# A change to a kernel

A Trainium2 kernel in raw Bass. Each change is traced through the code before it is run; then its result is given, and at the end why.

## The inputs

From the reference program:

~~~python
D_MODEL = 1024
BATCH = 1
SEQ = 512
DEPTH = 2
MLA_HEADS = 8
MLA_NOPE_DIM = 128
MLA_ROPE_DIM = 64
MLA_V_DIM = 128
MLA_Q_RANK = 384
MLA_KV_RANK = 256
ROPE_THETA = 10000.0
SWA_Q_HEADS = 16
SWA_KV_HEADS = 4
SWA_HEAD_DIM = 64
WINDOW = 128
REL_BUCKETS = 32
REL_MAX_DIST = 128
D_FF = 4 * D_MODEL
BLOCK = 128
LN_EPS = 1e-5
RMS_EPS = 1e-6
DEPTH_2 = 1
CHUNK = 64
Q_BLOCK = 128
EPS = 1e-6
MLSTM_HEADS = 4
MLSTM_HD = D_MODEL // MLSTM_HEADS
MLSTM_W = MLSTM_HEADS * MLSTM_HD
CONV_K = 4
DIFF_HEADS = 8
DIFF_HD = D_MODEL // (2 * DIFF_HEADS)
DIFF_W = DIFF_HEADS * 2 * DIFF_HD
RET_HEADS = 4
RET_HD = D_MODEL // RET_HEADS
RET_W = RET_HEADS * RET_HD
FFN_HIDDEN = -(-8 * D_MODEL // (3 * 256)) * 256
IN_SIZES = (MLSTM_W, MLSTM_W, MLSTM_W, MLSTM_W, MLSTM_HEADS, MLSTM_HEADS,
            DIFF_W, DIFF_W, DIFF_W,
            RET_W, RET_W, RET_W, RET_W,
            3 * D_MODEL)
N_IN = sum(IN_SIZES)
_drawn_inputs = setup_inputs
def setup_inputs(seed=0):
    out = dict(first_inputs(seed))
    for name, value in second_inputs(seed + 1).items():
        if name != "x":
            out[name + "_2"] = value
    return out
def setup_inputs(seed=0):
    import zlib
    import numpy as np
    out = dict(_drawn_inputs(seed))
    spreads = {}
    factors = {'mla_g_q': 8.0,
     'mla_g_kv': 8.0,
     'swa_sinks': 8.0,
     'rel_bias': 2.801,
     'diff_lambda_2': 4.661}
    for name, (base, spread) in spreads.items():
        noise = np.random.default_rng([zlib.crc32(name.encode()), seed]).standard_normal(out[name].shape)
        drawn = base * np.exp(spread * noise) if base else spread * noise
        out[name] = __import__('jax').numpy.asarray(drawn.astype(out[name].dtype))
    for name, factor in factors.items():
        out[name] = (out[name] * factor).astype(out[name].dtype)
    return out
~~~

## The kernel

This version passes the check below. Parts that the changes do not touch are left out, as marked.

~~~python
import numpy as np
from contextlib import ExitStack
P = 128
S = 512
T = S // P
D = 1024
KD = D // P
CH = 2048
MLA_HEADS, NOPE, ROPE, VDIM, QR, KVR = 8, 128, 64, 128, 384, 256
SWA_KV, SWA_DH, WINDOW, BUCKETS = 4, 64, 128, 32
SWA_G = 4
D_FF = 4 * D
FFN = 2816
FT = FFN // P
ALPHA = 4 ** 0.25
LN_EPS, RMS_EPS = 1e-5, 1e-6
MLA_SCALE = (NOPE + ROPE) ** -0.5
BIG = float(2.0 ** 100)
DIFF_SCALE = 64 ** -0.5
# ... lines 20 to 26 stand in the diff
    ("swa", 6, 9, 4, 32, 1, 5),
    ("ot", 0, 1, 2, 2, 0, 0),
# ... lines 29 to 43 left out
BASE, _at = {}, [0] * 6
for _name, *_n in PLAN:
    BASE[_name] = tuple(_at)
    _at = [a + b for a, b in zip(_at, _n)]
CHUNKS = _at[0]
def constants():
    f = np.float32
    i, j = np.arange(P)[:, None], np.arange(P)[None, :]
    half = ROPE // 2
# ... lines 53 to 92 left out
    def then(self, engine, instruction):
        self.k += 1
        instruction.then_inc(self.sem, 1)
        engine.wait_ge(self.sem, self.value())
def build(nc, a, out):
# ... lines 98 to 101 left out
    ds = bass.ds
    ctx = ExitStack()
    def sb(name, shape, dt=F32):
        return ctx.enter_context(nc.sbuf_tensor(name, shape, dt))
    def sem(name):
        return ctx.enter_context(nc.semaphore(name))
    X = sb("X", [P, T, D])
    Y = sb("Y", [P, T, D])
    XH, XL = sb("XH", [P, KD, S], F32R), sb("XL", [P, KD, S], F32R)
    YH, YL = sb("YH", [P, KD, S], F32R), sb("YL", [P, KD, S], F32R)
    RAW = [sb(f"RAW{s}", [P, CH]) for s in range(2)]
    WH = [sb(f"WH{s}", [P, CH], F32R) for s in range(2)]
    WL = [sb(f"WL{s}", [P, CH], F32R) for s in range(2)]
    GB = sb("GB", [P, 2, D])
    ident, identR = sb("ident", [P, P]), sb("identR", [P, P], F32R)
# ... lines 117 to 119 left out
    vec = sb("vec", [P, 112])
    st = sb("st", [P, 256])
    xtmp = sb("xtmp", [P, 2, S])
    ar = sb("ar", [P, 10240])
    scr = nc.dram_tensor("toeplitz", (16, P, 3 * P), F32, kind="Internal").ap()
    A = [ctx.enter_context(nc.psum_tensor(f"A{t}", [P, S], F32)) for t in range(4)]
    B = [ctx.enter_context(nc.psum_tensor(f"B{m}", [P, S], F32)) for m in range(2)]
    C = [ctx.enter_context(nc.psum_tensor(f"C{m}", [P, S], F32)) for m in range(2)]
    def cut(at, *shape):
        n = int(np.prod(shape))
        assert at + n <= 10240
        v = ar[:, at:at + n]
        if len(shape) == 2:
            v = v.rearrange("p (a b) -> p a b", a=shape[0])
        if len(shape) == 3:
            v = v.rearrange("p (a b c) -> p a b c", a=shape[0], b=shape[1])
        return v
    def grid(t, k, n, at=0):
        return t[:, at:at + k * n].rearrange("p (k n) -> p k n", k=k)
    def f32(ap):
        return ap.bitcast(F32)
    def tok(t):
        return slice(t * P, (t + 1) * P)
    def ln_b(n):
        return 8 * n
    NG0, NG2, GQ, GKV, SUBLN, CONV = 24, 32, 40, 43, 45, 48
# ... lines 146 to 148 left out
    hi_ready, lo_ready = sem("hi_ready"), sem("lo_ready")
    chunk_done = sem("chunk_done")
    tok_done = sem("tok_done")
    feat_done = sem("feat_done")
    a_free = [sem(f"a_free{t}") for t in range(4)]
    b_free = [sem(f"b_free{m}") for m in range(2)]
    c_free = [sem(f"c_free{m}") for m in range(2)]
# ... lines 156 to 162 left out
    def s_(name):
        if name not in stage_sems:
            stage_sems[name] = sem(name)
        return stage_sems[name]
# ... lines 167 to 175 left out
    def mlp_tile(name, n):
        return (0 if name == "mlp0" else 32) + n
# ... lines 178 to 187 stand in the diff
            return B[t], b_free[t], rb // 2 + 2, 3
        u = n0 + t - 2
        return C[u % 2], c_free[u % 2], u // 2, 2
    def head_out(name, m):
        u = BASE[name][3] + 2 + m
# ... lines 193 to 199 stand in the diff
    def eight_banks(a, b, c):
        four = [(A[t], a_free[t], a) for t in range(4)]
        rest = [(B[m], b_free[m], b // 2) for m in range(2)] + [(C[m], c_free[m], (c + 1 - m) // 2) for m in range(2)]
        return four + rest
    def banks_of(name):
        _, ra, rb, n0, _, _ = BASE[name]
# ... lines 206 to 208 left out
        _, ra, _, n0, _, _ = BASE[phase]
# ... lines 210 to 218 left out
    def wait_tok(e, t, g, c):
        if t < 3:
            e.wait_ge(tok_done, 3 * g + t + 1)
        else:
            e.wait_ge(chunk_done, c + 1)
    def wait_feat(e, m, f, c):
        if m == 0:
            e.wait_ge(feat_done, f + 1)
        else:
            e.wait_ge(chunk_done, c + 1)
# ... lines 229 to 242 stand in the diff
    G_I, G_F, G_T, G_L = cut(0, S), cut(512, S), cut(1024, S), cut(1536, S)
    G_B, G_U, G_EM, G_0, G_M = cut(2048, S), cut(2560, S), cut(3072, S), cut(3584, S), cut(9232, S)
    L_Q, L_K, L_V, L_A = cut(0, 2, S), cut(1024, 2, S), cut(2048, T, 258), cut(3080, T, S)
# ... lines 246 to 251 left out
    DIFF_STEPS, HEADS = 32, 8
# ... lines 253 to 257 left out
    W_MAX, W_NEG, W_SUM, W_ES, W_DEN, W_INV, NEGSINK, LAM = 100, 108, 116, 124, 132, 140, 148, 164
    NEGHALF, EPSILON, LN_EPSILON = 168, 172, 248
    U_COL, EM_COL, H_DEN, H_INV, H_SS, H_R, SLOPE = 192, 208, 224, 228, 232, 236, 240
    def stat(at, n=1):
        return st[:, at:at + n]
# ... lines 263 to 265 left out
    def _(sp):
# ... lines 267 to 278 left out
        def load_tokens(c0, w, halves=2):
# ... lines 280 to 291 left out
        w_in = rows(a["mla_w_in"][0])
        for kh in range(2):
            load_x(2 * kh)
# ... lines 295 to 306 stand in the diff
        w_uk = a["mla_w_uk"][0].rearrange("(k p) h v -> p k (h v)", p=P)
# ... lines 308 to 320 stand in the diff
        load_mlp(BASE["mlp0"][0], a["mlp_w_up"][0], a["mlp_w_down"][0])
        c0, w_kv, w_q = BASE["swa"][0], rows(a["kv_w_shared"]), rows(a["swa_w_q"][0])
        for j, src in enumerate((w_kv[:, :, 0:256], w_q[:, :, 0:256], w_kv[:, :, 256:512],
# ... lines 324 to 328 left out
        OFF = dict(mq=0, mk=D, mv=2 * D, mo=3 * D, gate_if=4 * D, dq=4 * D + 8, dk=5 * D + 8, dv=6 * D + 8,
                   rq=7 * D + 8, rk=8 * D + 8, rv=9 * D + 8, rg=10 * D + 8, gates=11 * D + 8)
        c0 = BASE["if"][0]
# ... lines 332 to 343 left out
        def load_mix(c0, n, w_o):
            for h in range(2):
                for kh in range(2):
                    c = c0 + 4 * h + kh
                    at = OFF["gates"] + n * D + 512 * h
# ... lines 349 to 357 left out
        c0 = BASE["diff"][0]
# ... lines 359 to 363 left out
        for n in range(2):
            c, at = c0 + HEADS + n, OFF["gates"] + D + 256 * n
            load(c, slot(c), (grid(RAW[slot(c)], 8, 256), w[:, :, at:at + 256]))
        c0, w_o = BASE["mix2"][0], rows(a["w_diff_out_2"][0])
        for n, (src, at) in enumerate(((w_o, 0), (w, OFF["gates"] + D + 512), (w_o, 512))):
# ... lines 369 to 372 left out
        c0, w_up, w_down = BASE["ffn"][0], rows(a["w_ffn_in_2"][0]), rows(a["w_ffn_out_2"][0])
# ... lines 374 to 392 left out
    def _(pe):
        def mm(dst, l, r, first, last):
            return nc.tensor.matmul(dst, l, r, start=first, stop=last)
        def mm3(dst, lh, ll, rh, rl, first, last):
            mm(dst, lh, rh, first, False)
            mm(dst, lh, rl, False, False)
            return mm(dst, ll, rh, False, last)
        def tokens(c, s, xh, xl, k0, nk, n, rnd, first=True, last=True, ready=None):
            pe.wait_ge(lo_ready, c + 1)
            wh, wl = grid(WH[s], nk, n), grid(WL[s], nk, n)
            for t in range(T):
                if first:
                    pe.wait_ge(a_free[t], rnd)
                for j in range(nk):
                    k = k0 + j
                    if ready and t == 0:
                        ready(k)
                    m = mm3(A[t][:, 0:n], xh[:, k, tok(t)], xl[:, k, tok(t)], wh[:, j, :], wl[:, j, :],
                            first and j == 0, last and j == nk - 1)
                if t == T - 1:
                    m.then_inc(chunk_done, 1)
                elif last:
                    m.then_inc(tok_done, 1)
        def tokens_half(c0, h, r0, xh, xl, ready=None):
            for kh in range(2):
                c = c0 + 2 * h + kh
                tokens(c, slot(c), xh, xl, 4 * kh, 4, 512, r0 + h, kh == 0, kh == 1, ready)
        def tokens_full(c0, r0, xh, xl, ready=None):
# ... lines 421 to 485 left out
        def features(c, s, xh, xl, use):
            pe.wait_ge(lo_ready, c + 1)
            wh, wl = grid(WH[s], KD, 256), grid(WL[s], KD, 256)
# ... lines 489 to 499 left out
        def transposed_tiles(name, src, done):
# ... lines 501 to 503 left out
            for t, k in order:
                bank, free, n = banks[k]
# ... lines 506 to 519 left out
        transposed_tiles("xt", X, lambda t: (x_in[t], 16))
# ... lines 521 to 530 stand in the diff
                for j in range(4):
# ... lines 532 to 594 stand in the diff
                mm(A[banks[h]][:, 0:n], M_QN[z][:, h, tok(q)], M_KN[z][:, h, 0:n], True, False)
                mm(A[banks[h]][:, n - P:n], identR[:], causalR[:], False, False)
            for h in range(2):
                rows = slice(64 * h, 64 * h + 64)
                mm(A[banks[h]][:, 0:n], M_QR[z][rows, tok(q)], M_KR[rows, 0:n], False, True).then_inc(s_("pair_s"), 1)
        def pair_weights(j):
            q = j % T
            for h in range(2):
                u = n0 + 2 * j + h
                pe.wait_ge(c_free[u % 2], u // 2)
                pe.wait_ge(s_("pair_p"), 2 * j + h + 1)
                for k in range(q + 1):
                    r = nc.tensor.transpose(C[u % 2][:, tok(k)], M_P[j % 2][:, h, tok(k)], ident[:])
                r.then_inc(s_("pair_t"), 1)
# ... lines 609 to 615 stand in the diff
                pe.wait_ge(c_free[u % 2], u // 2 + 1)
# ... lines 617 to 623 stand in the diff
            for u in (2 * x, 2 * x + 1):
                pair_unit(1, u)
        for j in range(PAIR_STEPS):
# ... lines 627 to 645 stand in the diff
            def down(i, h):
# ... lines 647 to 665 left out
        c0, ra, rb, n0, _, _ = BASE["swa"]
# ... lines 667 to 670 left out
        def query_part(p):
            g, m, half = 1 + p // 4, p // 2 % 2, p % 2
            c = c0 + 2 + g
            wh, wl = grid(WH[slot(c)], KD, 256), grid(WL[slot(c)], KD, 256)
# ... lines 675 to 684 left out
        def block_scores(j):
            g, n, bank = j // T, j % T, 2 * (j % 2)
# ... lines 687 to 741 left out
        c0, _, rb, n0, _, _ = BASE["if"]
# ... lines 743 to 778 left out
        c0, ra, rb, n0, _, _ = BASE["ml"]
# ... lines 780 to 818 left out
        c0, ra, rb, n0, _, _ = BASE["ret"]
# ... lines 820 to 835 left out
        c0, ra, rb, n0, _, _ = BASE["diff"]
# ... lines 837 to 928 left out
        c0, ra, _, n0, _, _ = BASE["mix2"]
# ... lines 930 to 935 left out
        for kh in range(2):
            tokens(c0 + 2 + kh, slot(c0 + 2 + kh), XH, XL, 4 * kh, 4, 512, ra + 1, kh == 0, kh == 1)
        for kh in range(2):
# ... lines 939 to 944 left out
        c, ra, rb, _, _, _ = BASE["ffn"]
        use, done = rb // 2, 0
        for n, tiles in enumerate((8, 8, 6)):
# ... lines 948 to 954 left out
            for h in range(2 if n < 2 else 1):
                for kh in range(2):
                    nk = min(4, tiles - 4 * kh)
# ... lines 958 to 961 left out
        for t, kh in ((0, 0), (1, 0), (0, 1), (1, 1), (2, 0), (2, 1), (3, 0), (3, 1)):
            nk = (4, 2)[kh]
            wh, wl = grid(WH[slot(c + kh)], nk, 512), grid(WL[slot(c + kh)], nk, 512)
# ... lines 965 to 976 left out
    def _(act):
        def split(c, per=0, i=0, more=None):
            if c >= CHUNKS:
                return
            s = slot(c)
            act.wait_ge(raw_in[s], 16 * (c // 2 + 1) + i * (16 * (per // 2)))
            if more is not None:
                act.wait_ge(raw_more[s], more)
            if c >= 2:
                act.wait_ge(chunk_done, c - 1 + i * per)
            n = columns(c)
            nc.scalar.activation(WH[s][:, 0:n], RAW[s][:, 0:n], ACT.Copy).then_inc(hi_ready, 1)
        def copy(dst, src, scale=1.0):
            return nc.scalar.activation(dst, src, ACT.Copy, scale=scale)
        def hi_transposed(name, dst):
            for k, (bank, _, _) in enumerate(banks_of(name)):
                act.wait_ge(turned, turn(name, k + 1))
                copy(dst[:, k, :], bank[:]).then_inc(turned_hi, 1)
        def hi_half(name, half, pairs, g=None, b=None):
            for p in pairs:
                act.wait_ge(turned, turn(name, 4 * half + p + 1))
                bank = edge_bank(name, half, p)[0]
# ... lines 999 to 1006 left out
        copy(identR[:], ident[:]).then_inc(masks_done, 1)
# ... lines 1008 to 1014 stand in the diff
                wait(t)
                nc.scalar.activation(C_N[:, t, at:at + width], A[t][:, 0:width], ACT.Square, scale=width ** -0.5,
                                     accum_out=stat(SS + 4 * n + t)).then_inc(s_("in_ss"), 1)
            for t in range(T):
                act.wait_ge(s_("in_r"), 4 * n + t + 1)
# ... lines 1020 to 1044 stand in the diff
            for h in range(2):
                if j >= 2:
# ... lines 1047 to 1050 left out
        def pair_weights(j):
            u, n = n0 + 2 * j, (j % T + 1) * P
            act.wait_ge(s_("pair_t"), 2 * j + 1)
            copy(M_PT[:, 0, 0:n], C[u % 2][:, 0:n]).then_inc(c_free[u % 2], 1)
        def pair_hi(j):
            i, q = j // T, j % T
            act.wait_ge(s_("pair_o"), j + 1)
# ... lines 1058 to 1082 stand in the diff
                split(c + 1)
        def deviation(name, t):
            act.wait_ge(norm_stats, norm(name, t + 1))
            nc.scalar.activation(stat(RS + t), stat(MV + 2 * t + 1), ACT.Sqrt, bias=stat(LN_EPSILON)).then_inc(norm_root, 1)
        def scaled(name, t):
            act.wait_ge(norm_inverse, norm(name, t + 1))
            copy(Y[:, t, :], Y[:, t, :], stat(RS + t)).then_inc(norm_scaled, 1)
# ... lines 1090 to 1125 left out
        c0, _, _, _, g0, f0 = BASE["swa"]
# ... lines 1127 to 1194 left out
        nc.scalar.activation(G_L, G_T, ACT.Exp, scale=-1.0).then_inc(s_("if_e"), 1)
# ... lines 1196 to 1198 left out
        c0, ra, rb, n0, g0, f0 = BASE["ml"]
        def head_rms(name, i, inv):
            for t in range(T):
                bank, free, n, per = head_bank(name, t)
# ... lines 1203 to 1205 left out
                else:
                    act.wait_ge(s_(name + "_o"), T * i + t + 1)
                    copy(L_H[:, t, :], bank[:, 0:256]).then_inc(free, 1)
# ... lines 1209 to 1211 left out
        def head_hi(name, i):
            for m in range(2):
                act.wait_ge(s_(name + "_t"), 2 * i + m + 1)
                copy(YH[:, ds(i * 2 + m, 1), :].rearrange("p a n -> p (a n)"), head_out(name, m)[0][:]).then_inc(s_(name + "_hi"), 1)
        def head_tokens(i, func):
            for t in range(T):
                if t < 3:
                    act.wait_ge(tok_done, 3 * g0 + t + 1 + i * 3)
                else:
                    act.wait_ge(chunk_done, c0 + 4 + i * 4)
                copy(L_V[:, t, 0:256], A[t][:, 0:256])
# ... lines 1223 to 1229 stand in the diff
        def before_conv(i, j):
            for m in range(2):
                if m == 0:
                    act.wait_ge(feat_done, f0 + j + 1 + i * 2)
                else:
                    act.wait_ge(chunk_done, c0 + j + 1 + i * 4)
                copy(L_PRE[:, m, 3:3 + S], B[m][:]).then_inc(b_free[m], 1)
# ... lines 1237 to 1262 left out
        nc.scalar.activation(G_EM, G_EM, ACT.Exp, scale=-1.0).then_inc(s_("if_g"), 1)
# ... lines 1264 to 1281 left out
        c0, ra, rb, n0, g0, f0 = BASE["ret"]
# ... lines 1283 to 1310 left out
        c0, _, _, _, g0, _ = BASE["dv"]
# ... lines 1312 to 1320 left out
        c0, ra, rb, n0, _, f0 = BASE["diff"]
# ... lines 1322 to 1381 left out
        c0, ra, _, _, g0, _ = BASE["mix2"]
# ... lines 1383 to 1395 left out
        c0, ra, _, _, g0, _ = BASE["wout"]
# ... lines 1397 to 1424 left out
        c, ra, rb, _, _, f0 = BASE["ffn"]
# ... lines 1426 to 1443 left out
        for h in range(2):
            for t in range(T):
                act.wait_ge(a_free[t], ra + 5 + h)
                nc.scalar.activation(SQUARES[:, t, 512 * h:512 * h + 512], Y[:, t, 512 * h:512 * h + 512], ACT.Square,
                                     scale=D ** -0.5, accum_out=stat(SS + 4 * h + t)).then_inc(s_("fin_ss"), 1)
# ... lines 1449 to 1453 left out
    def _(dve):
        step = Tally(dve_step)
        tt, stt, ts = nc.vector.tensor_tensor, nc.vector.scalar_tensor_tensor, nc.vector.tensor_scalar
        def then(x):
            step.then(dve, x)
        def split(c, per=0, i=0):
            if c >= CHUNKS:
                return
            s = slot(c)
            dve.wait_ge(hi_ready, c + 1 + i * per)
            n = columns(c)
            tt(WL[s][:, 0:n], RAW[s][:, 0:n], f32(WH[s][:, 0:n]), ALU.subtract).then_inc(lo_ready, 1)
        def lo_transposed(name, hi, lo):
            for k, (bank, free, _) in enumerate(banks_of(name)):
                dve.wait_ge(turned_hi, turn(name, k + 1))
                tt(lo[:, k, :], bank[:], f32(hi[:, k, :]), ALU.subtract).then_inc(free, 1)
        def lo_half(name, half, pairs, at, op):
            for p in pairs:
                dve.wait_ge(turned_hi, turn(name, 4 * half + p + 1))
                bank, free, _ = edge_bank(name, half, p)
                for e in range(2):
                    k, cols = 2 * p + e, slice(256 * half, 256 * half + 256)
# ... lines 1476 to 1478 left out
        nc.vector.memset(ROWS_T, 0.0).then_inc(rows_zero, 1)
        nc.vector.memset(ones[:], 1.0)
        split(0)
# ... lines 1482 to 1489 stand in the diff
        for g in range(SWA_KV):
            ts(stat(NEGSINK + 4 * g, 4).rearrange("p (e q) -> p e q", e=2),
               SINK_T[:, 4 * g:4 * g + 4].rearrange("p (q e) -> p e q", e=2), -1.0, None, ALU.mult)
        then(tt(LAMP_T, LAMB_T.rearrange("p (a b) n -> p a b n", b=2)[:, :, 0, :],
                LAMB_T.rearrange("p (a b) n -> p a b n", b=2)[:, :, 1, :], ALU.mult))
        nc.vector.tensor_reduce(stat(LAM, 2), LAMP_T, AX.X, ALU.add).then_inc(s_("lam_dot"), 1)
# ... lines 1496 to 1536 stand in the diff
            for h in range(2):
                dve.wait_ge(s_("pair_s"), 2 * j + h + 1)
                nc.vector.tensor_reduce(stat(NM + 4 * h + q), A[2 * (j % 2) + h][:, 0:(q + 1) * P], AX.X, ALU.max,
                                        negate=True).then_inc(s_("pair_m"), 1)
        def pair_normal(j):
            q = j % T
            n = (q + 1) * P
            for h in range(2):
                dve.wait_ge(a_free[2 * (j % 2) + h], ra + j // 2 + 1)
                then(nc.vector.reciprocal(stat(RINV + 4 * h + q), stat(SUM + 4 * h + q)))
                ts(M_P[j % 2][:, h, 0:n], M_P[j % 2][:, h, 0:n], stat(RINV + 4 * h + q), None, ALU.mult).then_inc(s_("pair_p"), 1)
        def pair_weights(j):
            u, n = n0 + 2 * j + 1, (j % T + 1) * P
            dve.wait_ge(s_("pair_t"), 2 * j + 2)
            nc.vector.tensor_copy(M_PT[:, 1, 0:n], C[u % 2][:, 0:n]).then_inc(c_free[u % 2], 1)
        def pair_lo(j):
            i, q = j // T, j % T
# ... lines 1554 to 1584 stand in the diff
        def moments(ln, t):
            then(half_moments(t, 1))
# ... lines 1587 to 1620 left out
        def residual(name, ln, n):
            c0, ra, _, _, g0, _ = BASE[name]
            for h in range(2):
                if h or n % 2:
                    split(c0 + 2 * h + 1)
                if h == 0:
# ... lines 1627 to 1633 stand in the diff
                    else:
# ... lines 1635 to 1637 left out
        def mlp(name, before, ln, n):
            c0, ra, rb, _, g0, f0 = BASE[name]
            def group(i, first, last):
                for j in range(4):
                    split(c0 + j + 1, 8, i)
                    for m in range(2):
                        n8 = 8 * i + 2 * j + m
                        dve.wait_ge(b_free[m], rb // 2 + j + 1 + i * 4)
                        tt(SQ_T[:, m, :], R_T[:, m, :], R_T[:, m, :], ALU.mult).then_inc(mlp_squared, 1)
                        dve.wait_ge(mlp_hi, mlp_tile(name, 0) + n8 + 1)
                        tt(YL[:, 2 * j + m, :], SQ_T[:, m, :], f32(YH[:, 2 * j + m, :]), ALU.subtract).then_inc(mlp_lo, 1)
# ... lines 1649 to 1675 left out
        c0, ra, rb, n0, _, f0 = BASE["swa"]
# ... lines 1677 to 1730 left out
        c0, _, _, _, _, f0 = BASE["if"]
# ... lines 1732 to 1757 left out
        c0, ra, rb, n0, _, f0 = BASE["ml"]
# ... lines 1759 to 1794 left out
        for m, at in enumerate((U_COL, EM_COL)):
# ... lines 1796 to 1823 left out
        c0, ra, rb, n0, _, f0 = BASE["ret"]
# ... lines 1825 to 1850 left out
        c0 = BASE["dv"][0]
        for c in range(c0, c0 + 4):
            split(c + 1)
        c0, ra, rb, n0, _, f0 = BASE["diff"]
# ... lines 1855 to 1908 left out
        c0, ra, _, _, g0, _ = BASE["mix2"]
# ... lines 1910 to 1926 left out
        c0, ra, _, _, g0, _ = BASE["wout"]
# ... lines 1928 to 1966 left out
        c, ra, rb, _, g0, f0 = BASE["ffn"]
# ... lines 1968 to 2010 left out
        tt, ts = nc.gpsimd.tensor_tensor, nc.gpsimd.tensor_scalar
        def then(x):
            step.then(pool, x)
        nc.gpsimd.memset(st[:], 0.0).then_inc(s_("st_zero"), 1)
        pool.wait_ge(s_("st_zero"), 1)
        for at, value in ((NEGHALF, -0.5), (EPSILON, RMS_EPS), (LN_EPSILON, LN_EPS)):
# ... lines 2017 to 2034 left out
        for at, n in ((NG0, 0), (NG2, 2)):
# ... lines 2036 to 2041 left out
        for at, n, m, src in vectors:
# ... lines 2043 to 2120 left out
~~~

## The check

Each version is built for the chip and then run in the instruction-level simulator with its race detector on. The run must end, and the outputs must be finite and agree with the reference within bounds. A version can fail by a data race, a semaphore race, a deadlock, NaN or inf, wrong values, a read of memory that it has not written, or a refusal by the build. The simulator fills memory that was never written with NaN and refuses most reads of bytes that still belong to an earlier tile.

## Change 1, to the kernel above

~~~diff
--- before.py
+++ after.py
@@ -20,7 +20,7 @@
 LAM_INIT = 0.2
 PLAN = [
     ("xt", 0, 1, 2, 2, 0, 0),
-    ("in", 4, 2, 2, 7, 1, 0),
+    ("in", 4, 2, 0, 7, 1, 0),
     ("pair", 8, 8, 0, 32, 0, 0),
     ("wo0", 4, 3, 0, 4, 2, 0),
     ("mlp0", 32, 9, 32, 4, 8, 16),
@@ -178,10 +178,19 @@
     def slot(c):
         return c % 2
     def wait_unit(e, i, u):
-        if u in (5, 7):
-            e.wait_ge(chunk_done, BASE["pair"][0] + 2 * i + (1 if u == 5 else 2))
+        if u in (4, 6):
+            e.wait_ge(chunk_done, BASE["pair"][0] + 2 * i + (1 if u == 4 else 2))
         else:
-            e.wait_ge(s_("pair_f"), 6 * i + min(u, 5) + 1)
+            e.wait_ge(s_("pair_f"), 5 * i + min(u, 4) + 1)
+    def unit_bank(n):
+        return n % 2 if n < PAIR_AHEAD else 0
+    def unit_taken(n):
+        if n < PAIR_AHEAD:
+            return s_("pair_u%d" % (n % 2)), n // 2 + 1
+        return s_("pair_u0"), (PAIR_AHEAD + 1) // 2 + n - PAIR_AHEAD + 1
+    def units_of(j):
+        i = (j + 6) // T
+        return i, () if i >= PAIRS else ((4,), (5, 6), (0, 1), (2, 3))[j % T]
     def head_bank(name, t):
         _, _, rb, n0, _, _ = BASE[name]
         if t < 2:
@@ -193,7 +202,9 @@
         return C[u % 2], c_free[u % 2], u // 2, 2
     def columns(c):
         p = c - BASE["pair"][0] if isinstance(c, int) else -1
-        return 4 * QR if isinstance(c, int) and c < 2 else 512 if 0 <= p < 8 and p % 2 else CH
+        if isinstance(c, int) and c < 4:
+            return 4 * QR
+        return (1664, 512)[p % 2] if 0 <= p < 8 else CH
     def c_all_free(pe, n):
         pe.wait_ge(c_free[0], (n + 1) // 2)
         pe.wait_ge(c_free[1], n // 2)
@@ -229,14 +240,14 @@
     cosT, sinT = xtmp[:, 0, :], xtmp[:, 1, :]
     RELB, ONEHOT, WINDOW_T, HEADS_T = (ar[0:32, 4300:4316], ar[0:32, 4320:4704], ar[0:16, 4704:5088], Y[0:16, T - 1, 0:3 * P])
     CAUSAL_T, FUTURE_T, SINK_T, LAMB_T = cut(5500, P), cut(5628, P), cut(5760, 16), cut(5780, 4, 64)
-    ROWS_T, LAMP_T = cut(4000, 2, P), cut(6040, 2, 64)
+    ROWS_T, LAMP_T = cut(4000, 2, P), cut(3800, 2, 64)
     M_QN, M_KN = [cut(1024 * z, 2, S) for z in range(2)], [cut(2048 + 1024 * z, 2, S) for z in range(2)]
     M_QR, M_P = [cut(4096 + 512 * z, S) for z in range(2)], [cut(5120 + 1024 * z, 2, S) for z in range(2)]
     M_V = [Y[:, z, :].rearrange("p (t n) -> p t n", t=T) for z in range(2)]
     M_PT = Y[:, 2, :].rearrange("p (h n) -> p h n", h=2)
-    M_T, M_KR = cut(8192, 2, S), cut(9216, S)
-    PAIRS, PAIR_STEPS, PAIR_UNITS = 4, 16, 8
-    C_N = cut(0, T, QR + KVR)
+    M_T, M_KR = cut(9112, 2, S), cut(8600, S)
+    PAIRS, PAIR_STEPS, PAIR_UNITS, PAIR_AHEAD = 4, 16, 7, 11
+    C_N = cut(6040, T, QR + KVR)
     R_T, SQ_T = cut(0, 2, S), cut(1024, 2, S)
     W_V, W_Q, W_KG = cut(0, T, 256), cut(1024, 2, 2, S), cut(3072, SWA_KV, S)
     W_B, W_S, W_PT = cut(5120, 2, 4, 256), cut(7168, 2, 4, 256), cut(9216, 2, S)
@@ -295,12 +306,9 @@
             load_x(2 * kh + 1)
             load(kh, slot(kh), (grid(RAW[kh], 4, QR), w_in[:, 4 * kh:4 * kh + 4, 0:QR]))
         for kh in range(2):
-            g, w, r0 = grid(RAW[kh], 4, 512), w_in[:, 4 * kh:4 * kh + 4, :], QR + KVR
-            half = ROPE // 2
+            g, w, r0 = grid(RAW[kh], 4, 384), w_in[:, 4 * kh:4 * kh + 4, :], QR + KVR
             load(2 + kh, slot(2 + kh),
                  (g[:, :, 256:320], w[:, :, r0:r0 + ROPE]), (g[:, :, 320:384], w[:, :, r0:r0 + ROPE]),
-                 *[(g[:, :, 384 + half * q:384 + half * q + half],
-                    w[:, :, r0 + half * (1 - q % 2):r0 + half * (1 - q % 2) + half]) for q in range(4)],
                  (g[:, :, 0:KVR], w[:, :, QR:QR + KVR]))
         c0 = BASE["pair"][0]
         w_uv = a["mla_w_uv"][0].rearrange("(k p) h v -> p k (h v)", p=P)
@@ -308,13 +316,11 @@
         w_uq = a["mla_w_uq"][0].rearrange("(k p) h v -> p k (h v)", p=P)
         with sp.Fori(0, PAIRS) as i:
             s = slot(c0)
-            g, hw, half = grid(RAW[s], 3, 512), NOPE + ROPE, ROPE // 2
+            g, hw = grid(RAW[s], 3, 384), NOPE + ROPE
             load(c0 + 2 * i, s,
                  *[(g[:, :, 128 * h:128 * h + 128], w_uq[:, :, ds(i * (2 * hw) + hw * h, NOPE)]) for h in range(2)],
                  *[(g[:, :, 256 + 64 * h:256 + 64 * h + 64], w_uq[:, :, ds(i * (2 * hw) + hw * h + NOPE, ROPE)]) for h in range(2)],
-                 *[(g[:, :, 384 + 64 * h + half * q:384 + 64 * h + half * q + half],
-                    w_uq[:, :, ds(i * (2 * hw) + hw * h + NOPE + half * (1 - q), half)]) for h in range(2) for q in range(2)],
-                 (grid(RAW[s], 2, 256, 1536), w_uk[:, :, ds(i * 256, 256)]))
+                 (grid(RAW[s], 2, 256, 1152), w_uk[:, :, ds(i * 256, 256)]))
             s = slot(c0 + 1)
             load(c0 + 1 + 2 * i, s, (grid(RAW[s], 2, 256), w_uv[:, :, ds(i * 256, 256)]))
         load_tokens(BASE["wo0"][0], a["mla_w_o"][0])
@@ -521,10 +527,15 @@
         _, ra, rb, n0, _, _ = BASE["in"]
         for kh in range(2):
             tokens(kh, slot(kh), XH, XL, 4 * kh, 4, QR, ra, kh == 0, kh == 1, ready_of("xt"))
-        for kh in range(2):
-            c, s = 2 + kh, slot(2 + kh)
-            pe.wait_ge(lo_ready, c + 1)
-            wh, wl = grid(WH[s], 4, 512), grid(WL[s], 4, 512)
+        def in_rope(kh):
+            wh, wl = grid(WH[slot(2 + kh)], 4, 384), grid(WL[slot(2 + kh)], 4, 384)
+            pe.wait_ge(lo_ready, 3 + kh)
+            for j in range(4):
+                k = 4 * kh + j
+                r = mm3(B[1][:], wh[:, j, KVR:384], wl[:, j, KVR:384], XH[:, k, :], XL[:, k, :], k == 0, k == 7)
+            return r
+        def in_keys(kh):
+            wh, wl = grid(WH[slot(2 + kh)], 4, 384), grid(WL[slot(2 + kh)], 4, 384)
             for t in range(T):
                 if kh == 0:
                     pe.wait_ge(a_free[t], ra + 1)
@@ -532,63 +543,82 @@
                     k = 4 * kh + j
                     r = mm3(A[t][:, 0:KVR], XH[:, k, tok(t)], XL[:, k, tok(t)], wh[:, j, 0:KVR], wl[:, j, 0:KVR],
                             k == 0, k == 7)
-                if kh == 1:
-                    r.then_inc(s_("in_kv"), 1)
-            for m in range(2):
-                for j in range(4):
-                    k, cols = 4 * kh + j, slice(256 + P * m, 384 + P * m)
-                    r = mm3(B[m][:], wh[:, j, cols], wl[:, j, cols], XH[:, k, :], XL[:, k, :], k == 0, k == 7)
-                if m == 1:
+                if t == T - 1:
                     r.then_inc(chunk_done, 1)
                 elif kh == 1:
                     r.then_inc(s_("in_kv"), 1)
+        def queries_by_feature():
+            for k in range(3):
+                u = n0 + 2 + k
+                pe.wait_ge(c_free[u % 2], u // 2)
+                for t in range(T):
+                    pe.wait_ge(a_free[t], ra + 1)
+                    r = nc.tensor.transpose(C[u % 2][:, tok(t)], C_N[:, t, tok(k)], ident[:])
+                r.then_inc(s_("in_t"), 1)
+        in_rope(0)
         pe.wait_ge(rows_in, ROWS_N * 16)
         pe.wait_ge(consts_in, CONSTS_N * 16)
         for m in range(2):
             r = nc.tensor.transpose(C[n0 % 2][:, tok(m)], ROWS_T[:, m, :], ident[:])
         r.then_inc(s_("vec_t"), 1)
         mm(C[(n0 + 1) % 2][0:16, 0:3 * P], RELB, ONEHOT, True, True).then_inc(s_("vec_t"), 1)
-        for k in range(5):
-            u = n0 + 2 + k
-            pe.wait_ge(c_free[u % 2], u // 2)
-            for t in range(T):
-                pe.wait_ge(a_free[t], ra + (1 if k < 3 else 2))
-                r = nc.tensor.transpose(C[u % 2][:, tok(t)], C_N[:, t, tok(k)], ident[:])
-            r.then_inc(s_("in_t"), 1)
-        c_all_free(pe, n0 + 7)
+        in_keys(0)
+        in_rope(1).then_inc(s_("in_rope"), 1)
+        queries_by_feature()
+        in_keys(1)
         pe.wait_ge(masks_done, 1)
         pe.wait_ge(consts_done, 1)
+        in_c = n0
+        def keys_by_feature():
+            for k in (3, 4):
+                u = in_c + 2 + k
+                pe.wait_ge(c_free[u % 2], u // 2)
+                for t in range(T):
+                    pe.wait_ge(a_free[t], BASE["in"][1] + 2)
+                    r = nc.tensor.transpose(C[u % 2][:, tok(t)], C_N[:, t, tok(k)], ident[:])
+                r.then_inc(s_("in_t"), 1)
         c0, ra, rb, n0, _, _ = BASE["pair"]
-        pe.wait_ge(s_("kr_ready"), 1)
-        for m in range(2):
-            pe.wait_ge(b_free[m], rb // 2)
         def pair_unit(i, u):
-            c = c0 + 2 * i + (1 if u >= 6 else 0)
-            sl = slot(c)
-            if u in (0, 6):
+            c = c0 + 2 * i + (1 if u >= 5 else 0)
+            sl, n = slot(c), PAIR_UNITS * i + u
+            bank = B[unit_bank(n)]
+            if u in (0, 5):
                 pe.wait_ge(lo_ready, c + 1)
-            pe.wait_ge(s_("pair_u"), PAIR_UNITS * i + u)
-            if u >= 6:
+            if n >= PAIR_AHEAD:
+                pe.wait_ge(*unit_taken(n - 1))
+            elif n >= 2:
+                pe.wait_ge(*unit_taken(n - 2))
+            elif n == 1:
+                pe.wait_ge(s_("rope_taken"), 1)
+            if u >= 5:
                 wh, wl = grid(WH[sl], 2, 256), grid(WL[sl], 2, 256)
                 for x in range(2):
-                    t = 2 * (u - 6) + x
+                    t = 2 * (u - 5) + x
                     for k in range(2):
-                        r = mm3(B[0][:, 256 * x:256 * x + 256], YH[:, 3 + k, tok(t)], YL[:, 3 + k, tok(t)],
+                        if n == 5 and x == 0:
+                            pe.wait_ge(c_free[(in_c + 5 + k) % 2], (in_c + 5 + k) // 2 + 1)
+                        r = mm3(bank[:, 256 * x:256 * x + 256], YH[:, 3 + k, tok(t)], YL[:, 3 + k, tok(t)],
                                 wh[:, k, :], wl[:, k, :], k == 0, k == 1)
             else:
-                keys = u in (2, 3)
+                keys = u in (3, 4)
                 nk, x0 = (2, 3) if keys else (3, 0)
-                at = P * (u - 2) if keys else P * (u if u < 2 else u - 2)
-                wh, wl = (grid(w[sl], 2, 256, 1536) if keys else grid(w[sl], 3, 512) for w in (WH, WL))
+                at = P * (u - 3) if keys else P * u
+                wh, wl = (grid(w[sl], 2, 256, 1152) if keys else grid(w[sl], 3, 384) for w in (WH, WL))
                 for k in range(nk):
-                    r = mm3(B[0][:], wh[:, k, at:at + P], wl[:, k, at:at + P], YH[:, x0 + k, :], YL[:, x0 + k, :], k == 0, k == nk - 1)
-            r.then_inc(chunk_done if u in (5, 7) else s_("pair_f"), 1)
+                    if n < 5:
+                        cu = in_c + 2 + x0 + k
+                        pe.wait_ge(c_free[cu % 2], cu // 2 + 1)
+                    r = mm3(bank[:], wh[:, k, at:at + P], wl[:, k, at:at + P], YH[:, x0 + k, :], YL[:, x0 + k, :], k == 0, k == nk - 1)
+            r.then_inc(chunk_done if u in (4, 6) else s_("pair_f"), 1)
         def pair_scores(j):
             i, q, z = j // T, j % T, (j // T) % 2
             n = (q + 1) * P
             if q == 0:
-                pe.wait_ge(s_("pair_u"), PAIR_UNITS * i + 6)
+                for u in (3, 4):
+                    pe.wait_ge(*unit_taken(PAIR_UNITS * i + u))
                 pe.wait_ge(s_("qr_ready"), i + 1)
+            if j == 0:
+                pe.wait_ge(s_("kr_ready"), 1)
             banks = [2 * (j % 2) + h for h in range(2)]
             for h in range(2):
                 pe.wait_ge(a_free[banks[h]], ra + j // 2)
@@ -609,7 +639,10 @@
         def pair_values(j):
             i, q = j // T, j % T
             if q == 0:
-                pe.wait_ge(s_("pair_u"), PAIR_UNITS * (i + 1))
+                for u in (5, 6):
+                    pe.wait_ge(*unit_taken(PAIR_UNITS * i + u))
+            if j == 0:
+                pe.wait_ge(*unit_taken(PAIR_AHEAD - 2))
             pe.wait_ge(s_("pair_lo"), j)
             for h in range(2):
                 u = n0 + 2 * j + h
@@ -617,7 +650,22 @@
                 for k in range(q + 1):
                     r = mm(B[1][:, tok(h)], M_V[i % 2][:, k, tok(h)], M_PT[:, h, tok(k)], k == 0, k == q)
             r.then_inc(s_("pair_o"), 1)
-        for u in range(PAIR_UNITS):
+        def output_part(t):
+            c = BASE["wo0"][0]
+            wh, wl = grid(WH[slot(c)], 4, 512), grid(WL[slot(c)], 4, 512)
+            if t == 0:
+                pe.wait_ge(lo_ready, c + 1)
+                pe.wait_ge(*unit_taken(PAIRS * PAIR_UNITS - 1))
+                pe.wait_ge(s_("pair_lo"), 8)
+            else:
+                pe.wait_ge(s_("wo_x"), t)
+            for k in range(4):
+                r = mm3(B[0][:], XH[:, k, tok(t)], XL[:, k, tok(t)], wh[:, k, :], wl[:, k, :], k == 0, k == 3)
+            r.then_inc(chunk_done if t == T - 1 else s_("wo_f"), 1)
+        pair_unit(0, 0)
+        pair_unit(0, 1)
+        keys_by_feature()
+        for u in range(2, PAIR_UNITS):
             pair_unit(0, u)
         for x in range(2):
             pair_scores(x)
@@ -627,19 +675,22 @@
             pair_weights(j)
             if j + 2 < PAIR_STEPS:
                 pair_scores(j + 2)
-            i, u = (j + 6) // T, 2 * ((j + 2) % T)
-            if i < PAIRS:
+            i, us = units_of(j)
+            for u in us[:1]:
                 pair_unit(i, u)
+            if 10 < j < 15:
+                output_part(j - 11)
             pair_values(j)
-            if i < PAIRS:
-                pair_unit(i, u + 1)
+            for u in us[1:]:
+                pair_unit(i, u)
+        pe.wait_ge(s_("wo_x"), T)
         pe.wait_ge(s_("pair_lo"), PAIR_STEPS)
         def b_all_free(n):
             pe.wait_ge(b_free[0], (n + 1) // 2)
             pe.wait_ge(b_free[1], n // 2)
         def normed(ln):
             return lambda t: (norm_scaled, norm(ln, t + 1))
-        tokens_half(BASE["wo0"][0], 0, BASE["wo0"][1], XH, XL)
+        tokens(BASE["wo0"][0] + 1, slot(BASE["wo0"][0] + 1), XH, XL, 4, 4, 512, BASE["wo0"][1])
         tokens_edge(BASE["wo0"][0] + 2, BASE["wo0"][1] + 1, XH, XL, "ln0", normed("ln0"))
         def mlp(name, first, first_done, last, last_done):
             c0, ra, rb, _, _, _ = BASE[name]
@@ -1008,7 +1059,7 @@
         split(0)
         hi_transposed("xt", XH)
         split(1)
-        split(2, more=16 * 6)
+        split(2, more=16 * 2)
         act.wait_ge(s_("st_zero"), 1)
         def latents(n, wait, at, width):
             for t in range(T):
@@ -1020,25 +1071,31 @@
                 nc.scalar.activation(C_N[:, t, at:at + width], A[t][:, 0:width], ACT.Copy,
                                      scale=stat(RS + 4 * n + t)).then_inc(a_free[t], 1)
         latents(0, lambda t: wait_tok(act, t, 0, 1), 0, QR)
-        split(3, more=16 * 6)
-        split(4, more=16 * 6 + 128)
+        split(3, more=16 * 2)
         act.wait_ge(s_("lam_dot"), 1)
         nc.scalar.activation(stat(LAM, 2), stat(LAM, 2), ACT.Exp).then_inc(s_("lam_exp"), 1)
-        latents(1, lambda t: act.wait_ge(s_("in_kv"), t + 1), QR, KVR)
+        def latents_hi(ks):
+            for k in ks:
+                act.wait_ge(s_("in_t"), k + 1)
+                g = (GQ + k) if k < 3 else (GKV + k - 3)
+                nc.scalar.activation(YH[:, k, :], C[(BASE["in"][3] + 2 + k) % 2][:], ACT.Copy,
+                                     scale=vec[:, g:g + 1]).then_inc(s_("in_hi"), 1)
         act.wait_ge(consts_done, 1)
-        for k in range(5):
-            act.wait_ge(s_("in_t"), k + 1)
-            g = (GQ + k) if k < 3 else (GKV + k - 3)
-            nc.scalar.activation(YH[:, k, :], C[(BASE["in"][3] + 2 + k) % 2][:], ACT.Copy,
-                                 scale=vec[:, g:g + 1]).then_inc(s_("in_hi"), 1)
+        split(4, more=16 * 2 + 64)
+        latents_hi(range(3))
+        latents(1, lambda t: act.wait_ge(s_("in_kv"), t + 1) if t < T - 1 else act.wait_ge(chunk_done, 4), QR, KVR)
         c0, ra, rb, n0, g0, _ = BASE["pair"]
         def pair_unit(i, u):
             wait_unit(act, i, u)
-            if u == 6:
-                x = copy(M_V[i % 2][:, 0:2, :], B[0][:].rearrange("p (t n) -> p t n", t=2))
+            n = PAIR_UNITS * i + u
+            bank = B[unit_bank(n)]
+            if u == 5:
+                x = copy(M_V[i % 2][:, 0:2, :], bank[:].rearrange("p (t n) -> p t n", t=2))
+            elif u == 0:
+                x = copy(M_QN[i % 2][:, 0, :], bank[:])
             else:
-                x = copy((M_QN, M_KN)[u // 2][i % 2][:, 0, :], B[0][:], 1.0 if u == 0 else MLA_SCALE)
-            x.then_inc(s_("pair_u"), 1)
+                x = copy(M_KN[i % 2][:, 0, :], bank[:], MLA_SCALE)
+            x.then_inc(unit_taken(n)[0], 1)
         def pair_exp(j):
             q = j % T
             n = (q + 1) * P
@@ -1058,25 +1115,30 @@
             copy(XH[:, 2 * i:2 * i + 2, tok(q)], B[1][:, 0:256].rearrange("p (h n) -> p h n", h=2)).then_inc(s_("pair_hi"), 1)
         pair_unit(0, 0)
         split(c0 + 1)
-        pair_unit(0, 2)
-        pair_unit(0, 6)
-        split(c0 + 2, more=16 * 6 + 256)
+        latents_hi((3, 4))
+        pair_unit(0, 3)
+        pair_unit(0, 5)
+        split(c0 + 2, more=16 * 2 + 128)
         pair_exp(0)
         pair_unit(1, 0)
         split(c0 + 3)
         pair_exp(1)
-        pair_unit(1, 2)
+        pair_unit(1, 3)
         for j in range(PAIR_STEPS):
-            i, u = (j + 6) // T, 2 * ((j + 2) % T)
+            i, us = units_of(j)
             pair_weights(j)
+            if j in (1, 5):
+                split(c0 + 4 + j // 2, more=16 * 2 + 192 + 64 * (j // T))
             if j + 2 < PAIR_STEPS:
                 pair_exp(j + 2)
-            if i < PAIRS and u != 4:
-                pair_unit(i, u)
+            for u in us:
+                if u in (0, 5) and us[0] == u:
+                    pair_unit(i, u)
             pair_hi(j)
-            if j in (1, 5):
-                split(c0 + 4 + j // 2, more=16 * 6 + 384 + 128 * (j // T))
-            elif j in (2, 6, 9, 10):
+            for u in us[1:]:
+                if u in (0, 3, 5):
+                    pair_unit(i, u)
+            if j in (2, 6, 9, 10):
                 split(c0 + (5 + (j // T) * 2 if j < 9 else j - 1))
         def splits(c0, n):
             for c in range(c0, c0 + n):
@@ -1223,7 +1285,7 @@
                 nc.scalar.activation(L_O[:, t, :], A[t][:, 256:512], func).then_inc(a_free[t], 1)
         def pairs_in(name, kh):
             s = slot(BASE[name][0] + 2 + kh)
-            return 16 * (6 + (32 if s == slot(BASE["pair"][0]) else 0) + (4 if name == "ret" else 0))
+            return 16 * (2 + (16 if s == slot(BASE["pair"][0]) else 0) + (4 if name == "ret" else 0))
         def split_pair(name, kh, i, ahead):
             split(c0 + 2 + kh + (4 if ahead else 0), 4, i, more=pairs_in(name, kh) + 16 + (16 if ahead else 0) + i * 16)
         act.wait_ge(s_("ml_zero"), 1)
@@ -1482,8 +1544,6 @@
         lo_transposed("xt", XH, XL)
         split(1)
         split(2)
-        split(3)
-        split(4)
         dve.wait_ge(consts_in, CONSTS_N * 16)
         nc.vector.tensor_copy(causalR[:], CAUSAL_T)
         nc.vector.tensor_copy(futureR[:], FUTURE_T)
@@ -1496,41 +1556,55 @@
         dve.wait_ge(s_("lam_exp"), 1)
         then(tt(stat(LAM + 2), stat(LAM + 1), stat(LAM), ALU.subtract))
         then(ts(stat(LAM + 2), stat(LAM + 2), -LAM_INIT, None, ALU.add))
-        _, _, rb, n0, _, _ = BASE["in"]
-        for m, table in enumerate((cosT, sinT)):
-            if m == 0:
-                dve.wait_ge(s_("in_kv"), 5)
-            else:
-                dve.wait_ge(chunk_done, 4)
-            x = stt(M_T[:, m, :], B[m][:], MLA_SCALE, table, ALU.mult, ALU.mult)
-            x.then_inc(b_free[m], 1)
-        for m in range(2):
-            dve.wait_ge(b_free[m], rb // 2 + 1)
-        tt(M_KR, M_T[:, 0, :], M_T[:, 1, :], ALU.add).then_inc(s_("kr_ready"), 1)
+        n0 = BASE["in"][3]
         dve.wait_ge(s_("vec_t"), 2)
         then(nc.vector.tensor_copy(vec[:, 0:CONV], C[n0 % 2][:, 0:CONV]))
         nc.vector.tensor_copy(vec[:, CONV:CONV + 64], C[n0 % 2][:, P:P + 64]).then_inc(c_free[n0 % 2], 1)
         tt(HEADS_T, C[(n0 + 1) % 2][0:16, 0:3 * P], WINDOW_T, ALU.add).then_inc(c_free[(n0 + 1) % 2], 1)
         ts(vec[:, SUBLN:SUBLN + 1], vec[:, SUBLN:SUBLN + 1], 1.0 - LAM_INIT, None, ALU.mult).then_inc(consts_done, 1)
-        for k in range(5):
-            u = (n0 + 2 + k) % 2
-            g = (GQ + k) if k < 3 else (GKV + k - 3)
-            dve.wait_ge(s_("in_hi"), k + 1)
-            stt(YL[:, k, :], C[u][:], vec[:, g:g + 1], f32(YH[:, k, :]), ALU.mult, ALU.subtract).then_inc(c_free[u], 1)
+        split(3)
+        dve.wait_ge(s_("lam_exp"), 1)
+        then(tt(stat(LAM + 2), stat(LAM + 1), stat(LAM), ALU.subtract))
+        then(ts(stat(LAM + 2), stat(LAM + 2), -LAM_INIT, None, ALU.add))
+        def latents_lo(ks):
+            for k in ks:
+                u = (BASE["in"][3] + 2 + k) % 2
+                g = (GQ + k) if k < 3 else (GKV + k - 3)
+                dve.wait_ge(s_("in_hi"), k + 1)
+                stt(YL[:, k, :], C[u][:], vec[:, g:g + 1], f32(YH[:, k, :]), ALU.mult, ALU.subtract).then_inc(c_free[u], 1)
+        def rotated(bank, scale=None):
+            half = ROPE // 2
+            for q in range(4):
+                to, of = slice(half * q, half * q + half), slice(half * (q ^ 1), half * (q ^ 1) + half)
+                if scale:
+                    x = stt(M_T[to, 1, :], bank[of, :], scale, sinT[to, :], ALU.mult, ALU.mult)
+                else:
+                    x = tt(M_T[to, 1, :], bank[of, :], sinT[to, :], ALU.mult)
+            return x
+        split(4)
+        latents_lo(range(3))
+        dve.wait_ge(s_("in_rope"), 1)
+        then(rotated(B[1], MLA_SCALE))
+        stt(M_T[:, 0, :], B[1][:], MLA_SCALE, cosT, ALU.mult, ALU.mult).then_inc(s_("rope_taken"), 1)
+        dve.wait_ge(s_("rope_taken"), 1)
+        tt(M_KR, M_T[:, 0, :], M_T[:, 1, :], ALU.add).then_inc(s_("kr_ready"), 1)
         c0, ra, rb, n0, _, _ = BASE["pair"]
         def pair_unit(i, u):
             wait_unit(dve, i, u)
-            if u == 7:
-                x = nc.vector.tensor_copy(M_V[i % 2][:, 2:4, :], B[0][:].rearrange("p (t n) -> p t n", t=2))
+            n = PAIR_UNITS * i + u
+            bank = B[unit_bank(n)]
+            if u == 6:
+                x = nc.vector.tensor_copy(M_V[i % 2][:, 2:4, :], bank[:].rearrange("p (t n) -> p t n", t=2))
             elif u == 1:
-                x = nc.vector.tensor_copy(M_QN[i % 2][:, 1, :], B[0][:])
-            elif u == 3:
-                x = ts(M_KN[i % 2][:, 1, :], B[0][:], MLA_SCALE, None, ALU.mult)
+                x = nc.vector.tensor_copy(M_QN[i % 2][:, 1, :], bank[:])
+            elif u == 4:
+                x = ts(M_KN[i % 2][:, 1, :], bank[:], MLA_SCALE, None, ALU.mult)
             else:
-                x = tt(M_T[:, u - 4, :], B[0][:], (cosT, sinT)[u - 4], ALU.mult)
-            x.then_inc(s_("pair_u"), 1)
-            if u == 5:
-                dve.wait_ge(s_("pair_u"), PAIR_UNITS * i + 6)
+                then(rotated(bank))
+                x = tt(M_T[:, 0, :], bank[:], cosT, ALU.mult)
+            x.then_inc(unit_taken(n)[0], 1)
+            if u == 2:
+                dve.wait_ge(*unit_taken(n))
                 tt(M_QR[i % 2], M_T[:, 0, :], M_T[:, 1, :], ALU.add).then_inc(s_("qr_ready"), 1)
         def pair_max(j):
             q = j % T
@@ -1554,31 +1628,45 @@
             dve.wait_ge(s_("pair_hi"), j + 1)
             tt(XL[:, 2 * i:2 * i + 2, tok(q)], B[1][:, 0:256].rearrange("p (h n) -> p h n", h=2),
                f32(XH[:, 2 * i:2 * i + 2, tok(q)]), ALU.subtract).then_inc(s_("pair_lo"), 1)
+        def output_part(t):
+            c = BASE["wo0"][0]
+            if t < T - 1:
+                dve.wait_ge(s_("wo_f"), t + 1)
+            else:
+                dve.wait_ge(chunk_done, c + 1)
+            x = X[:, t, 0:512]
+            stt(x, x, ALPHA, B[0][:], ALU.mult, ALU.add).then_inc(s_("wo_x"), 1)
+        pair_unit(0, 1)
         split(c0 + 1)
-        for u in (1, 3, 4, 5, 7):
+        latents_lo((3, 4))
+        for u in (2, 4, 6):
             pair_unit(0, u)
         split(c0 + 2)
         pair_max(0)
         pair_unit(1, 1)
         split(c0 + 3)
         pair_max(1)
-        pair_unit(1, 3)
+        pair_unit(1, 2)
         pair_normal(0)
         for j in range(PAIR_STEPS):
-            i, u = (j + 6) // T, 2 * ((j + 2) % T)
+            i, us = units_of(j)
             if j + 1 < PAIR_STEPS:
                 pair_normal(j + 1)
             pair_weights(j)
+            if j in (1, 5):
+                split(c0 + 4 + j // 2)
             if j + 2 < PAIR_STEPS:
                 pair_max(j + 2)
-            if i < PAIRS and u == 4:
-                pair_unit(i, u)
+            for u in us[:1]:
+                if u in (2, 4):
+                    pair_unit(i, u)
+            if 10 < j < 15:
+                output_part(j - 11)
             pair_lo(j)
-            if i < PAIRS:
-                pair_unit(i, u + 1)
-            if j in (1, 5):
-                split(c0 + 4 + j // 2)
-            elif j in (2, 6, 9, 10):
+            for u in us[1:]:
+                if u in (1, 6):
+                    pair_unit(i, u)
+            if j in (2, 6, 9, 10):
                 split(c0 + (5 + (j // T) * 2 if j < 9 else j - 1))
         def half_moments(t, h):
             return nc.vector.bn_stats(stat(ST6 + 12 * t + 6 * h, 6), Y[:, t, 512 * h:512 * h + 512])
@@ -1627,7 +1715,11 @@
                     split(c0 + 2)
                 for t in range(T):
                     wait_tok(dve, t, g0 + h, c0 + 2 * h + 1)
-                    stt(Y[:, t, 512 * h:512 * h + 512], X[:, t, 512 * h:512 * h + 512], ALPHA, A[t][:], ALU.mult, ALU.add).then_inc(a_free[t], 1)
+                    y, x = (v[:, t, 512 * h:512 * h + 512] for v in (Y, X))
+                    if name == "wo0" and h == 0:
+                        tt(y, x, A[t][:], ALU.add).then_inc(a_free[t], 1)
+                    else:
+                        stt(y, x, ALPHA, A[t][:], ALU.mult, ALU.add).then_inc(a_free[t], 1)
                     dve.wait_ge(a_free[t], ra + h + 1)
                     if h == 0:
                         half_moments(t, 0)
~~~

### Trace

1. Inventory, in diff order.
- PLAN "in": 2 B uses become 0.
- `wait_unit`, `unit_bank`, `unit_taken`, `units_of`: 7 units per pair, banks B[0]/B[1], semaphores `pair_u0`/`pair_u1`.
- `columns`: 1536 for chunks 0..3, 1664/512 in the pair phase.
- `ar` map: LAMP_T, M_T, M_KR and C_N move.
- SP: rotated weight copies dropped.
- PE: `in_rope`, `in_keys`, the feature transposes, new bank waits, `output_part`.
- ACT: `more` counts and order.
- DVE: `rotated`, `latents_lo`, a repeated LAM block, `output_part`; `residual` takes a pre-scaled X for wo0.

2. Memory map. C_N is 6040..8600, M_KR 8600..9112, M_T 9112..10136 of 10240, LAMP_T 3800..3928. LAMB_T ends at 6036 and ROWS_T starts at 4000, so the early set is disjoint. C_N now overlaps M_P (5120..7168). Can `pair_exp(0)` overwrite C_N while PE reads it? M_P is written after `pair_s`, whose matmul follows `keys_by_feature` on PE; the Trainium skill's TensorE page has matmuls start and complete in program order. M_KN[1] covers LAMP_T and ROWS_T, but it is written in pair 1, after DVE consumed `vec_t`. That closes the map.

3. DMA counts. Chunks 2 and 3 have 3 transfers each; the old 7 matched `16 * 6`, so all but one go to `raw_more`, and 3 gives `16 * 2`. A pair chunk has 5, giving 64: chunk 4 is 32+64, chunk 6 is 32+128, chunk 8 (j=1) is 32+192, chunk 10 (j=5) is 32+256. `pairs_in` has 2+16 = 2+4*4. Columns: 4*384=1536, and 3*384+512=1664, so every column split is loaded.

4. Input phase, first trips. PE `in_rope(0)` waits `lo_ready` 3. DVE's split(2) supplies it after `lo_transposed("xt")`, so B[1] is already read out. ACT: `latents(0)`, split(3) needs `chunk_done` 2, then the LAM exp. DVE waits `lam_exp`, then `vec_t` 2, then raises `consts_done`. PE meanwhile runs `in_keys(0)`, whose only new need is `a_free` from `latents(0)`; its T-1 increment makes `chunk_done` 3. ACT split(4) waits for exactly 3. DVE split(3) gives `lo_ready` 4 for `in_rope(1)`. Is there a cycle? DVE's move of split(3) behind `consts_done` needs only PE work under `lo_ready` 3. No cycle.

5. Feature transposes. n0=2. k=0 uses u=4 and `c_free[0]` 2 (xt plus vec); u=5 needs `c_free[1]` 2 (xt plus HEADS); u=6 needs 3, from `latents_lo(0)`. DVE reaches that after split(4), already enabled. `in_keys(1)` gives three `in_kv` and `chunk_done` 4, which `latents(1)` waits for. The later u=7, 8 wait `a_free` ra+2.

6. Does the repeated block `then(tt(stat(LAM + 2), stat(LAM + 1), stat(LAM), ALU.subtract))` spoil LAM? It recomputes from LAM and LAM+1, which it does not modify, and subtracts LAM_INIT once again from the fresh difference. Same value.

7. RoPE. `rotated` writes quadrant q from bank quadrant q^1; the old weight order, half*(1-q%2), is the same swap. Operands are one PSUM slice and one SBUF slice, so the Vector page's rule on two SBUF inputs in different quadrants is not touched. The partition starts are 0, 32, 64, 96. M_T[:,1] is closed by `then`, M_T[:,0] by `rope_taken` or `unit_taken(n)` before the add. Only after `rope_taken` does PE write unit 1 into B[1].

8. Banks and counts. Units n=0..10 alternate; `unit_taken(10)` is `pair_u0` 6 and n=11 gives 7, which continues the count. n=11 waits for 10, the last user of B[0]; n=2..10 wait for n-2. `pair_values(0)` takes B[1] after `unit_taken(9)`, the last B[1] unit. Increments to one semaphore by ACT and DVE are separated by PE's wait on the preceding one. `pair_f` has 5 per pair: u=0,1,2,3,5, and `min(u, 4)` maps u=5 to the fifth. Units 4 and 6 give the two chunk increments.

9. YL/YH readiness now lies in the `c_free` waits: for n=0, cu=4,5,6; for n=3,4, cu=7,8 after the last `stt`. n=1 and 2 repeat the first set; n=5 has its own. For j=0, scores wait n=3, 4, `qr_ready`, `kr_ready`. For pair 1 the waits are `pair_u0` 6 and 7, while unit 7 is on `pair_u1`: is M_QN[1] head 0 ordered? PE waited `unit_taken(7)` before n=9, ahead of `pair_scores(4)`. Ordered.

10. Loop trips. Before the loop PE issues scores(0), 7, 8, scores(1), 9, 10; ACT exp(0), 7, split(7), exp(1), 10; DVE max(0), 8, split(7), max(1), 9. All waits point backward. j=1: split(8) needs `chunk_done` 7, given by n=11 at j=0; u=5 is taken by ACT before `pair_hi`, u=6 by DVE after `pair_lo`, matching PE. j=3: u=2 by DVE, u=3 by ACT after `pair_hi`. j=5 needs `chunk_done` 9 (n=18 at j=4). j=9, 10: splits 12 and 13 need 11 and 12, from n=25 and n=27. `units_of(10)` is empty. Each unit has one consumer.

11. Output part, j=11..14. PE waits `lo_ready` 13, unit 27 and `pair_lo` 8: XH columns 0..3 are pairs 0 and 1. Later parts wait `wo_x` t, so B[0] is read before reuse. t=3 increments `chunk_done` to 13, which DVE awaits as c+1. DVE runs this before `pair_lo(j)`, PE before `pair_values(j)`; no inversion. X becomes ALPHA*X plus half the sum, and `residual` adds A without ALPHA for h=0 only. PE waits `wo_x` 4 before the A matmuls, so DVE's reread follows its writes. Those matmuls start afresh at k=4 and bring `chunk_done` to 14.

12. Later B users: "in" no longer increments `b_free`, and BASE drops by 2 with it, one per bank. The last B readers are covered by `wo_x` 4 and `pair_lo` 16.

13. Weighing. No step yields a fault. The riskiest access is `pair_values(0)` writing B[1] while units were still alternating; `pe.wait_ge(*unit_taken(PAIR_AHEAD - 2))` closes it. Unprinted Pool code and partition checks by the builder leave some doubt; the forecast is a pass.

Verdict before the run: it passes the check (chance of passing: 83 in 100).

### Result

The version failed with a data race.

~~~text
RaceCondition: Single-core race (core 0)
WRITE(ar) without proper synchronization with prior op READ(ar) which is DVE instruction #40, but this WRITE is only synchronized with DVE instructions through #39.
Prior Instruction I-13432 : DVE TensorTensor wait:S[rope_taken]>=1 out=[dt.float32@ar_set+8600:[[10240, 128], [1, 512]]] in=[dt.float32@ar_set+9112:[[10240, 128], [1, 512]], dt.float32@ar_set+9624:[[10240, 128], [1, 512]]] op=AluOpType.add  update:S[kr_ready]++1
Current Instruction I-13442 : DVE TensorTensor wait:S[pair_f]>=3 out=[dt.float32@ar_set+9624:[[10240, 32], [1, 512]]] in=[dt.float32@B0_set+16384:[[512, 32], [1, 512]], dt.float32@xtmp_set+512:[[1024, 32], [1, 512]]] op=AluOpType.mult 
~~~

## Trying a fix

The current instruction, with its wait for `pair_f` 3, is the first multiply of `rotated(bank)` in unit 2 of pair 0. It writes `M_T[0:32, 1, :]` at 9624. The prior instruction, DVE #40, is the add into `M_KR` at 8600, which reads 9112 and 9624 and raises `kr_ready`. DVE is ordered only through #39, by its `rope_taken` wait. That wait precedes the add's reads and cannot cover them. Before the change PE waited for `kr_ready` ahead of every pair unit, so DVE's wait on a unit carried the add's end. The change moved that wait to `pair_scores(0)`, after unit 2. DVE has to see `kr_ready` 1 before it rewrites `M_T`. A wait behind the add supplies this and leaves PE's early units free. Later rewrites follow a `pair_max` whose scores waited for `qr_ready`.

~~~diff
--- before.py
+++ after.py
@@ -1589,4 +1589,5 @@
         dve.wait_ge(s_("rope_taken"), 1)
         tt(M_KR, M_T[:, 0, :], M_T[:, 1, :], ALU.add).then_inc(s_("kr_ready"), 1)
+        dve.wait_ge(s_("kr_ready"), 1)
         c0, ra, rb, n0, _, _ = BASE["pair"]
         def pair_unit(i, u):
~~~

The new wait orders the end of the add, and so both its reads, before all writes of unit 2 into `M_T`. Its only producer is the add just issued, so it closes no cycle, and no count changes because the semaphore is raised once. The banks, the unit counts and the output part were recounted without a second fault. The remaining risk is one hidden behind this early stop, in the later pair steps or in left-out code. A pass is likely. Chance of passing: 83 in 100.

The patched version passed the check.

The pass confirms the missing order between the add and the next overwrite of `M_T`. The patched version was not run on a chip. The wait cures the fault and no part of the change is given up. Standing directly behind the add, it also holds unit 1, `split(c0 + 1)` and `latents_lo((3, 4))` on DVE until the add ends, although none of them touches `M_T`. The same wait placed directly before `for u in (2, 4, 6):` would order the overwrite too and would not hold those operations.

## Why change 1 failed

The checker's rule, from the message, is that DVE program order alone does not order a write after an earlier DVE read; a wait that implies the end of the read, or an explicit drain, must come between. Before the change PE's wait for `kr_ready` ahead of the units gave this order. After it, unit 2 itself waited for `unit_taken(0)`, which ACT gives, and for `c_free` counts raised before the add. Of DVE's work around the add, PE's earlier waits reached only to `rope_taken` 1, in unit 1.

A chip would probably not be harmed (not run). The Trainium skill's PSUM page makes the queue strict FIFO, and its Vector page measures stale same-engine reads after writes, removed by one intervening operation. Here the hazard is the reverse, with unit 1, a split and two `latents_lo` operations between.

The trace in hindsight. Step 7 stopped short: "M_T[:,1] is closed by `then`, M_T[:,0] by `rope_taken` or `unit_taken(n)` before the add." Those waits order the writes before the add. The opposite direction, the next overwrite of M_T after the add has read it, was never asked about, and no wait was named for it.

Step 9 listed `kr_ready` among the waits for j=0, and the printed code puts `pair_scores(0)` after pair 0's units, so the needed facts were on the page. Following unit 2's `pair_f` count back through PE would have found no path from `kr_ready`.

For later pairs the same overwrite is ordered: PE's scores at q == 0 wait for `qr_ready` i + 1, and DVE's `pair_max` waits for those scores before it takes the next pair's unit 2. Only the first trip was open, and the patched version adds its wait there. Step 13's "No step yields a fault" fell with step 7.

Step 2 was also inexact, without consequence here: `M_KN[1]` (3072..4096) covers only the first 96 columns of ROWS_T (4000..4256), and the rest lies under `M_QR[0]`, which is written already in pair 0.

To carry over. When a change moves a wait later on one engine, list the buffers that the wait also protected through later semaphores, and check for each scratch tile that its next overwrite, even on the reading engine itself, follows a wait or an explicit drain that implies the read has finished.
